# A change to a kernel

A Trainium2 kernel in raw Bass. Each change is traced through the code before it is run; then its result is given, and at the end why.

## The inputs

From the reference program:

~~~python
D_MODEL = 1024
BATCH = 1
SEQ = 128
DEPTH = 2
DEC_BATCH = 1
DEC_SEQ = 128
PAST_LEN = 128
GRID_W = 64
MIX_WIDTH = D_MODEL
DA_HEADS = 4
DA_QK = 64
DA_V = 2 * DA_QK
DA_WIDTH = DA_HEADS * DA_V
NA_HEADS = 4
NA_DIM = 64
NA_WIDTH = NA_HEADS * NA_DIM
NA_ROWS = 8
NA_COLS = 16
NA_QBLOCK = 16
NA_KBAND = 2 * NA_COLS
POOL_WINDOWS = (2, 4, 8, 16)
POOL_CH = 64
POOL_WIDTH = len(POOL_WINDOWS) * POOL_CH
IN_COLS = 3 * DA_WIDTH + 3 * NA_WIDTH + POOL_WIDTH
ROPE_THETA = 10000.0
Q_BLOCK = 128
N_EXPERTS = 64
TOP_K = 8
N_GROUPS = 8
TOPK_GROUPS = 4
EXPERT_DIM = 256
SHARED_DIM = 256
ROUTED_SCALE = 2.5
EPS = 1e-6
NEG = -1e30
kernel_name = 'hybrid_diffattn_natten_pool_moe_prefix_step'
_drawn_inputs = setup_inputs
def setup_inputs(seed: int = 0) -> dict:
    key = jax.random.key(seed)
    ks = iter(jax.random.split(key, 40))
    D = D_MODEL
    def nrm(shape, s):
        return jax.random.normal(next(ks), shape, jnp.float32) * s
    return {
        'x_prompt': nrm((BATCH, SEQ, D), 1.0),
        'x_sample': nrm((DEC_BATCH, DEC_SEQ, D), 1.0),
        'cache_diff_k': nrm((DEC_BATCH, DEPTH, PAST_LEN, DA_HEADS, 2 * DA_QK), 1.0),
        'cache_diff_v': nrm((DEC_BATCH, DEPTH, PAST_LEN, DA_HEADS, DA_V), 1.0),
        'cache_na_k': nrm((DEC_BATCH, DEPTH, PAST_LEN, NA_HEADS, NA_DIM), 1.0),
        'cache_na_v': nrm((DEC_BATCH, DEPTH, PAST_LEN, NA_HEADS, NA_DIM), 1.0),
        'c': nrm((DEC_BATCH, D), 1.0),
        'c_ctx': nrm((D,), 1.0),
        'w_ada': nrm((DEPTH, D, 6 * D), 0.5 * D ** -0.5),
        'b_ada': nrm((DEPTH, 6 * D), 0.02),
        'g_pre_mix': 1.0 + nrm((DEPTH, D), 0.02),
        'g_post_mix': 1.0 + nrm((DEPTH, D), 0.02),
        'g_pre_ffn': 1.0 + nrm((DEPTH, D), 0.02),
        'g_post_ffn': 1.0 + nrm((DEPTH, D), 0.02),
        'w_in': nrm((DEPTH, D, IN_COLS), D ** -0.5),
        'w_out': nrm((DEPTH, MIX_WIDTH, D), MIX_WIDTH ** -0.5),
        'diff_lambda': nrm((DEPTH, 4, DA_QK), 0.1),
        'g_diff': 1.0 + nrm((DEPTH, DA_V), 0.02),
        'na_bias': nrm((DEPTH, NA_HEADS, 2 * NA_ROWS - 1, 2 * NA_COLS - 1), 0.1),
        'pool_w': nrm((DEPTH, len(POOL_WINDOWS), POOL_CH, POOL_CH), POOL_CH ** -0.5),
        'pool_scale': 1.0 + nrm((DEPTH, POOL_WIDTH), 0.02),
        'w_router': nrm((DEPTH, D, N_EXPERTS), D ** -0.5),
        'b_router': nrm((DEPTH, N_EXPERTS), 0.01),
        'w_gate': nrm((DEPTH, N_EXPERTS, D, EXPERT_DIM), D ** -0.5),
        'w_up': nrm((DEPTH, N_EXPERTS, D, EXPERT_DIM), D ** -0.5),
        'w_down': nrm((DEPTH, N_EXPERTS, EXPERT_DIM, D), EXPERT_DIM ** -0.5),
        'ws_gate': nrm((DEPTH, D, SHARED_DIM), D ** -0.5),
        'ws_up': nrm((DEPTH, D, SHARED_DIM), D ** -0.5),
        'ws_down': nrm((DEPTH, SHARED_DIM, D), SHARED_DIM ** -0.5),
    }
def setup_inputs(seed=0):
    import zlib
    import numpy as np
    out = dict(_drawn_inputs(seed))
    spreads = {}
    factors = {'g_post_ffn': 3.71, 'na_bias': 5.89, 'pool_scale': 3.372}
    for name, (base, spread) in spreads.items():
        noise = np.random.default_rng([zlib.crc32(name.encode()), seed]).standard_normal(out[name].shape)
        drawn = base * np.exp(spread * noise) if base else spread * noise
        out[name] = __import__('jax').numpy.asarray(drawn.astype(out[name].dtype))
    for name, factor in factors.items():
        out[name] = (out[name] * factor).astype(out[name].dtype)
    return out
~~~

## The kernel

This version passes the check below. Parts that the changes do not touch are left out, as marked.

~~~python
import math
from contextlib import ExitStack
import numpy as np
import concourse.bass as bass
from concourse import mybir
D = 1024
DEPTH = 2
T = 128
NG = 2
PAST = 128
P = 128
KT = D // P
# ... lines 13 to 16 left out
NA_ROWS, NA_COLS, GRID_W = 8, 16, 64
# ... lines 18 to 20 left out
NA_AT = 3 * DA_W
POOL_AT = NA_AT + 3 * NA_W
N_EXP, F = 64, 256
FT = F // P
# ... lines 25 to 28 left out
HALF = 512
SLOTS = 64
PAIRS = N_EXP // 2
ROUNDS = NG * T // SLOTS
VISITS = PAIRS * ROUNDS
NULL = VISITS
BIG = 3e38
ADA = 6
ITEM = 12288
GU, DN = 4096, 8192
BLOCK, RING = 4096, 6
QUARTER = D // 4
BCAST = 4
# ... lines 42 to 63 left out
def const_layout():
    at, where = 0, {}
# ... lines 66 to 71 left out
def program(nc, io):
    f32, f32r, bf16, i32 = mybir.dt.float32, mybir.dt.float32r, mybir.dt.bfloat16, mybir.dt.int32
    ALU, ACT, AX = mybir.AluOpType, mybir.ActivationFunctionType, mybir.AxisListType
    where, n_const = const_layout()
    base = 16512
    cursor = [base]
    def sb(name, shape, dt=f32, at=None):
        size = int(np.prod(shape[1:])) * (2 if dt == bf16 else 4)
        size = (size + 31) // 32 * 32
        start = cursor[0] if at is None else at
        if at is None:
            cursor[0] += size
        assert start + size <= 229344, (name, start + size)
        return nc.alloc_sbuf_tensor_at(name, shape, dt, offset=start)
    W = sb("weights", [P, 2 * ITEM])
    Wr = sb("weights_split", [P, 2 * ITEM], f32r, at=base)
    x = sb("x", [P, NG, D])
    h = sb("h", [P, NG, D])
    hT = sb("hT", [P, KT, NG, T])
    probs = sb("probs", [P, 8, 2 * T], at=cursor[0] - 8192)
    hThi = sb("hT_high", [P, KT, NG, T], f32r, at=cursor[0] - 8192)
    mb = sb("mod_bcast", [P, 3, NG, D])
    rawv = sb("mod_raw", [P, ADA, QUARTER])
    modcol = sb("mod_cols", [P, 2, KT, NG])
    gd = sb("g_diff", [P, DEPTH, DA_V])
    lam4 = sb("lambda_rows", [P, DEPTH, 4, DA_QK])
    const = sb("const", [P, n_const])
    nlam = sb("minus_lambda", [P, DEPTH, 4])
    silu_c = sb("silu_c", [P, NG, KT])
    c_in = sb("c_in", [P, NG, KT])
    cb = sb("c_columns", [P, KT, NG, 16])
# ... lines 103 to 109 left out
    earlier = sb("earlier", [P, P], bf16)
    ones = sb("ones", [P, P], bf16)
# ... lines 112 to 114 left out
    shared_region = cursor[0]
    U = sb("U", [P, NG, IN_COLS])
# ... lines 117 to 123 left out
    hTfull = sb("hT_full", [P, KT, NG, T], at=qkT_at)
# ... lines 125 to 129 left out
    pscale = sb("pool_scale", [P, 4 * POOL_CH])
    sq = cdk[:, :]
    pooledT = cnk[:, :].rearrange("p (w t) -> p w t", w=2)
    wT = probs[:, 4:8, :].rearrange("p h (b q) -> p (h b) q", q=T)
# ... lines 134 to 139 stand in the diff
    xgT = sb("gathered", [P, 2, KT, P])
    pick = sb("pick", [P, 2, NG, 2 * SLOTS + 8], bf16)
    put = sb("put", [P, 2, NG * T], f32r)
    y_at = cursor[0]
    yhi = sb("y_hi", [P, D], f32r)
    ylo = sb("y_lo", [P, D], f32r)
    silu = sb("silu", [P, F])
    hid = sb("hidden", [P, F])
    hidT = sb("hiddenT", [P, FT, P])
    slot_gate = sb("slot_gate", [P, 2])
    RK = sb("slot_of", [P, NG, 2 * (VISITS + 1)])
    G3 = sb("gate_parts", [P, NG, N_EXP, 3], bf16)
    visits = sb("visits", [1, VISITS + 8], i32)
    n_visits = sb("n_visits", [1, 8], i32)
    shid = sb("shared_hidden", [P, NG, F], at=xgT_at)
# ... lines 155 to 161 stand in the diff
    found = sb("found", [P, NG, N_EXP])
    maskf = sb("chosen", [P, NG, N_EXP])
    maskb = sb("chosen16", [P, NG, N_EXP], bf16)
    gates = sb("gates", [P, NG, N_EXP])
    rk = sb("rank", [P, NG, N_EXP])
    t8 = sb("top8_of_group", [P, NG * N_EXP_GROUPS, 8])
    gsc = sb("group_score", [P, NG * N_EXP_GROUPS])
# ... lines 169 to 185 stand in the diff
    with ctx:
        PS = ctx.enter_context(nc.psum_tensor("PS", [P, 8, HALF], f32))
        def sem(name):
            return ctx.enter_context(nc.semaphore(name))
        x_in, const_in, c_loaded = sem("x_in"), sem("const_in"), sem("c_loaded")
        block_in = [sem(f"block_in{k}") for k in range(RING)]
        vec_in, small_in, router_in = sem("vec_in"), sem("small_in"), sem("router_in")
        kv_out, y_out = sem("kv_out"), sem("y_out")
        dve_step, act_step, pool_step = sem("dve_step"), sem("act_step"), sem("pool_step")
        c_silu, c_cols, consts16 = sem("c_silu"), sem("c_cols"), sem("consts16")
        ada_mm, mod_ready, bcast = sem("ada_mm"), sem("mod_ready"), sem("bcast")
        bc_mm, mc_mm, modcol_ready = sem("bc_mm"), sem("mc_mm"), sem("modcol_ready")
        full_a, full_d, lam_in = sem("full_a"), sem("full_d"), sem("lam_in")
        squares, rstd_ready, h_ready = sem("squares"), sem("rstd_ready"), sem("h_ready")
        tr_mm, hT_a, hT_d = sem("tr_mm"), sem("hT_a"), sem("hT_d")
        u_mm, u_a, u_d = sem("u_mm"), sem("u_a"), sem("u_d")
        lam_e_in, lam_e = sem("lam_e_in"), sem("lam_e")
        rope_done, ct_mm, ct_ready = sem("rope_done"), sem("ct_mm"), sem("ct_ready")
        qk_mm, qk_a, qk_d = sem("qk_mm"), sem("qk_a"), sem("qk_d")
        sd_mm, sd_max, sd_exp, comb_ready = sem("sd_mm"), sem("sd_max"), sem("sd_exp"), sem("comb_ready")
        wt_mm, wt_a, wt_d, pv_mm = sem("wt_mm"), sem("wt_a"), sem("wt_d"), sem("pv_mm")
        oa_sq, oa_ms, oa_rstd = sem("oa_sq"), sem("oa_ms"), sem("oa_rstd")
        pt_mm, pt_ready, pm_mm = sem("pt_mm"), sem("pt_ready"), sem("pm_mm")
        ns_mm, ns_max, ns_exp = sem("ns_mm"), sem("ns_max"), sem("ns_exp")
        nwt_mm, nwt_a, nwt_d, npv_mm, cat_done = sem("nwt_mm"), sem("nwt_a"), sem("nwt_d"), sem("npv_mm"), sem("cat_done")
        wo_mm, resid = sem("wo_mm"), sem("resid")
        w_high, w_low = sem("w_high"), sem("w_low")
        x_hi, x_rest, x_mid, x3_ready = sem("x_hi"), sem("x_rest"), sem("x_mid"), sem("x3_ready")
        rlog_mm, s_ready, mask_ready, rank_mm = sem("rlog_mm"), sem("s_ready"), sem("mask_ready"), sem("rank_mm")
        item_ready, item_mm, table_ready = sem("item_ready"), sem("item_mm"), sem("table_ready")
# ... lines 216 to 221 stand in the diff
        L = [{n: sem(f"{n}_{l}") for n in LOOP} for l in range(DEPTH)]
        block = ctx.enter_context(nc.Block())
        def rows(w):
            return w.rearrange("(p j) n -> p (j n)", p=P)
        def pair_at(l, buf):
            return (PAIR_AT[l] + 3 * buf) % RING * BLOCK
        def use_block(engine, layer, what):
            k = next(FIRST_BLOCK[l] + b.index(what) for l, b in enumerate(STATIC) if what in b and layer in (None, l))
            at = ring_of(k)
            engine.wait_ge(block_in[at], 16 * loads_of(k))
            return W[:, at * BLOCK:(at + 1) * BLOCK]
# ... lines 233 to 237 left out
        def block_done(engine, k):
# ... lines 239 to 251 left out
            elif what[0] == "shared_gu":
                engine.wait_ge(sh_mm, NG * (l + 1))
            else:
                engine.wait_ge(shd_mm, l + 1)
        def split_block(l, name, part):
            m = SPLIT.index((l, (name, part)))
            k = FIRST_BLOCK[l] + STATIC[l].index((name, part))
            at, hi = ring_of(k) * BLOCK, ring_of(k + 1) * BLOCK
            return m, k, W[:, at:at + BLOCK], Wr[:, at:at + BLOCK], Wr[:, hi:hi + BLOCK]
        def load_pair(sp, l, buf, expert, names=("w_gate", "w_up", "w_down")):
            at = pair_at(l, buf)
            gu = W[:, at:at + 2 * GU].rearrange("p (e g n) -> p e g n", e=2, g=2)
            dn = W[:, at + DN:at + ITEM].rearrange("p (e n) -> p e n", e=2)
            for name in names:
                dst, done = {"w_gate": (gu[:, :, 0, :], "gu_in"), "w_up": (gu[:, :, 1, :], "gu_in"), "w_down": (dn, "dn_in")}[name]
                src = io[name][l, bass.ds(expert, 2), :, :].rearrange("e (p j) n -> p e (j n)", p=P)
                sp.dma_start(dst, src).then_inc(L[l][f"{done}{buf}"], 16)
        @block.sync
        def _(sp):
# ... lines 271 to 275 left out
            for l in range(DEPTH):
                for m, what in enumerate(STATIC[l]):
                    k = FIRST_BLOCK[l] + m
                    at = ring_of(k)
# ... lines 280 to 289 left out
                    if what[0] == "ada":
                        src = [cols("w_ada", what[1], what[2] * D, D)[:, 4 * what[3]:4 * what[3] + 4, :]]
                    elif what[0] == "in":
                        src = [cols("w_in", l, what[1] * HALF, HALF, "(j p) n -> p j n")]
                    elif what[0] == "out":
                        src = [cols("w_out", l, what[1] * HALF, HALF, "(j p) n -> p j n")]
                    elif what[0] == "shared_gu":
                        src = [cols("ws_gate", l, 0, F), cols("ws_up", l, 0, F)]
                    else:
                        src = [cols("ws_down", l, 0, D)]
# ... lines 300 to 311 left out
                count = sp.value_load(n_visits[0:1, 0:1], min_val=PAIRS, max_val=VISITS)
                with sp.Fori(2, count, 2) as i:
                    for b in range(2):
                        visit = sp.value_load(visits[0:1, bass.ds(i + b, 1)], min_val=0, max_val=NULL)
# ... lines 316 to 328 left out
        def _(pool):
# ... lines 330 to 333 left out
            def step(ins):
                ins.then_inc(pool_step, 1)
                steps[0] += 1
# ... lines 337 to 354 left out
            for l in range(DEPTH):
                def small(dst, src):
                    pool.dma_start(dst, src).then_inc(small_in, 16)
# ... lines 358 to 366 left out
                pool.dma_start(wr[:, :, :], rows(io["w_router"][l]).rearrange("p (j e) -> p j e", j=KT)).then_inc(router_in, 16)
# ... lines 368 to 384 left out
                step(nc.gpsimd.tensor_tensor(qk5[:, :, :, 0, :], qk5[:, :, :, 0, :], tmp5[:, :, :, 0, :], ALU.subtract))
                step(nc.gpsimd.tensor_tensor(qk5[:, :, :, 1, :], qk5[:, :, :, 1, :], tmp5[:, :, :, 1, :], ALU.add))
                idle()
                pool.sem_inc(rope_done, 1)
                pool.wait_ge(u_a, 5 * (l + 1))
                for name, at, n in (("new_diff_k", DA_W, DA_W), ("new_diff_v", 2 * DA_W, DA_W),
                                    ("new_na_k", NA_AT + NA_W, NA_W), ("new_na_v", NA_AT + 2 * NA_W, NA_W)):
                    pool.dma_start(io[name][0, l].rearrange("t h d -> t (h d)"), U[:, 0, at:at + n]).then_inc(kv_out, 16)
                root_of_heads(NG * l + 1)
# ... lines 394 to 399 stand in the diff
        @block.tensor
        def _(pe):
            mm = nc.tensor.matmul
            def transpose_rows(g, banks, by="t (j p) -> t j p"):
                for j in range(KT):
                    src = h[:, g, :].rearrange(by, j=KT)[:, j, :]
                    last = nc.tensor.transpose(PS[:, banks + j // 4, (j % 4) * P:(j % 4 + 1) * P], src, ident)
                last.then_inc(tr_mm, 1)
# ... lines 408 to 410 left out
            def attention(l, g):
                n = NG * l + g + 1
                K = T * (1 + g)
# ... lines 414 to 417 left out
                for k in range(12):
                    if k < 8:
                        src = U[:, g, k * P:(k + 1) * P]
                    else:
                        src = U[:, g, NA_AT + (k - 8) * P:NA_AT + (k - 7) * P]
# ... lines 423 to 494 left out
            def spread(l, i, banks):
                m = VECTORS.index(("ada", l, i, 0)) // 2
                pe.wait_ge(mod_ready, m + 1)
                row = ADA * l + i
                for g in range(NG):
                    one = C["pick32"][:, 16 * g + row:16 * g + row + 1]
                    for q in range(4):
                        rs_ = slice(32 * q, 32 * q + 32)
                        last = mm(PS[:, banks[q], g * QUARTER:(g + 1) * QUARTER], one[rs_, :].to_broadcast([32, P]),
                                  rawv[rs_, i, :], start=True, stop=True)
                last.then_inc(bc_mm, 1)
# ... lines 506 to 559 left out
            for l in range(DEPTH):
                S = L[l]
                if l:
                    pe.wait_ge(resid, 2 * NG * l)
# ... lines 564 to 576 left out
                for k in range(6):
                    src = cdk[:, k * P:(k + 1) * P] if k < 4 else cnk[:, (k - 4) * P:(k - 3) * P]
# ... lines 579 to 586 left out
                def spread_first(is_low, is_last):
                    if is_low:
                        pe.wait_ge(mod_ready, last_in[7])
                        spread(l, 2, (0, 1, 2, 7))
                    elif is_last:
                        pe.wait_ge(bcast, BCAST * (4 * l + 1))
                        spread(l, 3, (0, 1, 2, 7))
                def spread_next(is_low, is_last):
                    if is_low:
                        pe.wait_ge(bcast, BCAST * (4 * l + 2))
                        spread(l, 4, (0, 1, 2, 7))
                for n in range(2):
                    split_product(l, "out", n, 3 * l + 1, [5 + n, 3 + n], wo_mm, (spread_first, spread_next)[n])
# ... lines 600 to 648 stand in the diff
                        for g in range(NG):
                            for part in range(3):
                                last = mm(PS[:, 5 + half, j * P:(j + 1) * P], x3[:, g, part, jj, :], pick[:, u % 2, g, 0:P],
                                          start=(g, part) == (0, 0), stop=(g, part) == (1, 2), skip_group_check=True)
                    last.then_inc(S["ga_mm"], 1)
                def scatter_prep(u):
                    for g in range(NG):
                        nc.tensor.transpose(PS[:, 4, 64 * g:64 * (g + 1)].bitcast(bf16), pick[:, u % 2, g, 0:P], ident16[:, :])
                    for g in range(NG):
                        last = mm(PS[:, 4, 128:134], pick[:, u % 2, g, 0:P], pick[:, u % 2, g, P:P + 6],
# ... lines 659 to 675 left out
                def visit(i, b):
# ... lines 677 to 682 left out
                    pe.wait_ge(S["ylo_done"], i * 2 + (2 * b + 2))
# ... lines 684 to 686 left out
                    for j in range(FT):
                        src = hid[:, :].rearrange("t (p j) -> t j p", j=FT)[:, j, :]
# ... lines 689 to 696 left out
                    w = W[:, pair_at(l, b) + DN:pair_at(l, b) + ITEM].rearrange("p (e j n) -> p e j n", e=2, j=FT)
                    for n, bank in enumerate((6, 5)):
                        for j in range(FT):
                            for e in range(2):
                                last = mm(PS[64 * e:64 * e + 64, bank, :], hidT[:, j, 64 * e:64 * e + 64],
                                          w[:, e, j, n * HALF:(n + 1) * HALF], start=j == 0, stop=j == FT - 1,
# ... lines 703 to 715 stand in the diff
                pe.wait_ge(S["ylo_done"], count * 2 + 2)
                scatter(1)
                pe.wait_ge(S["sc_mm"], count + 1)
                mm(PS[0:1, 7, 0:1], ident[:, 0:1], ident[:, 0:1], start=True, stop=True).then_inc(acc_done, 1)
        @block.scalar
        def _(act):
            run = nc.scalar.activation
            def rows_out(r):
                for g in range(NG):
                    act.wait_ge(tr_mm, NG * r + g + 1)
                    run(hT[:, 0:4, g, :], PS[:, 2 * g, :].rearrange("p (j t) -> p j t", j=4), ACT.Copy).then_inc(hT_a, 1)
            def high_rows(r):
                for g in range(NG):
                    act.wait_ge(tr_mm, NG * r + g + 1)
# ... lines 730 to 732 left out
            def modulated_rows(l):
                act.wait_ge(modcol_ready, l + 1)
                for g in range(NG):
                    act.wait_ge(tr_mm, NG * 3 * l + g + 1)
# ... lines 737 to 743 left out
                    run(hThi[:, 4:8, g, :], hTfull[:, 4:8, g, :], ACT.Copy).then_inc(hT_a, 1)
            def spread_out(l, i, slot, banks):
                act.wait_ge(bc_mm, 4 * l + i - 1)
                for q in range(4):
                    run(mb[:, slot, :, q * QUARTER:(q + 1) * QUARTER],
                        PS[:, banks[q], :].rearrange("p (g n) -> p g n", g=NG), ACT.Copy).then_inc(bcast, 1)
            def high_weights(l, name, part):
# ... lines 751 to 754 left out
                run(hi, w, ACT.Copy).then_inc(w_high, 1)
            def norm_squares(src, ready=None, count=0):
                for g in range(NG):
                    if ready is not None:
                        act.wait_ge(ready, count + g + 1)
                    run(h[:, g, :], src(g), ACT.Square, scale=D ** -0.5, accum_out=ss[:, g:g + 1]).then_inc(squares, 1)
            def attention(l, g):
# ... lines 762 to 771 left out
                for k in range(8):
                    src = PS[:, 3 + k // 4, (k % 4) * K:(k % 4 + 1) * K] if g == 0 else PS[:, 3 + k // 2, (k % 2) * K:(k % 2 + 1) * K]
# ... lines 774 to 778 left out
                for k in range(NA_H):
                    src = PS[:, 5 + k // 2, (k % 2) * K:(k % 2 + 1) * K]
# ... lines 781 to 784 left out
                run(sq, PS[:, 2, :], ACT.Square).then_inc(oa_sq, 1)
                act.wait_ge(nwt_mm, n)
                run(wT[:, 0:4, :], PS[:, 3, :].rearrange("p (k t) -> p k t", k=4), ACT.Copy).then_inc(nwt_a, 1)
            act.wait_ge(c_loaded, 32)
            run(silu_c[:, :, :], c_in[:, :, :], ACT.Silu).then_inc(c_silu, 1)
            for l in range(DEPTH):
# ... lines 791 to 796 left out
                if l == 0:
                    act.wait_ge(lam_e_in, 1)
                    run(nlam[:, :, 2:4], nlam[:, :, 2:4], ACT.Exp).then_inc(lam_e, 1)
# ... lines 800 to 805 left out
                for n in range(5):
                    act.wait_ge(u_mm, 10 * l + 2 * n + 1)
                    run(U[:, 0, n * HALF:(n + 1) * HALF], PS[:, (4 + 2 * n) % 8, :], ACT.Copy).then_inc(u_a, 1)
# ... lines 809 to 812 left out
                run(cacheT[:, 4:6, :], PS[:, 7, 0:256].rearrange("p (k t) -> p k t", k=2), ACT.Copy).then_inc(ct_ready, 1)
# ... lines 814 to 817 left out
                high_weights(l, "out", 1)
                spread_out(l, 2, 2, (0, 1, 2, 7))
                spread_out(l, 3, 0, (0, 1, 2, 7))
                spread_out(l, 4, 1, (0, 1, 2, 7))
# ... lines 822 to 850 stand in the diff
                        run(silu[:, :], PS[:, 4, 0:F], ACT.Silu).then_inc(S["silu_done"], 1)
                        act.wait_ge(S["ga_mm"], i * 2 + (2 * b + 3))
                        run(*gathered(1 - b, 0), ACT.Copy).then_inc(S["xg_a"], 1)
                        act.wait_ge(S["ht_mm"], i + (b + 1))
                        run(hidT[:, :, :], PS[:, 7, 0:F].rearrange("p (j s) -> p j s", j=FT), ACT.Copy).then_inc(S["hidT_done"], 1)
                        for n, bank in enumerate((6, 5)):
                            act.wait_ge(S["down_mm"], i * 2 + (2 * b + n + 1))
                            run(yhi[:, n * HALF:(n + 1) * HALF], PS[:, bank, :], ACT.Copy).then_inc(S["yhi_done"], 1)
# ... lines 859 to 861 left out
        def _(dve):
            v = nc.vector
            steps = [0]
            def step(ins):
                ins.then_inc(dve_step, 1)
                steps[0] += 1
            def settled():
                dve.wait_ge(dve_step, steps[0])
            def rows_out(r):
                for g in range(NG):
                    dve.wait_ge(tr_mm, NG * r + g + 1)
                    v.tensor_copy(hT[:, 4:8, g, :], PS[:, 2 * g + 1, :].rearrange("p (j t) -> p j t", j=4)).then_inc(hT_d, 1)
# ... lines 874 to 881 left out
            def low_weights(l, name, part):
                m, _, w, lo, hi = split_block(l, name, part)
                dve.wait_ge(w_high, m + 1)
                v.tensor_tensor(lo, w, hi.bitcast(f32), ALU.subtract).then_inc(w_low, 1)
# ... lines 886 to 904 left out
            def modulated_rows(l):
                dve.wait_ge(mc_mm, l + 1)
                for i in range(2):
                    at = PS[:, 4, 2 * i * P:2 * (i + 1) * P].rearrange("p (b q g c) -> p q b g c", b=2, q=4, g=NG)
# ... lines 909 to 923 left out
            def pre_norm(q, bcasts):
                for g in range(NG):
                    dve.wait_ge(rstd_ready, NG * q + g + 1)
                    dve.wait_ge(bcast, bcasts)
                    step(v.scalar_tensor_tensor(h[:, g, :], x[:, g, :], rstd[:, g:g + 1], mb[:, 1, g, :], ALU.mult, ALU.mult))
                    settled()
                    v.tensor_tensor(h[:, g, :], h[:, g, :], mb[:, 0, g, :], ALU.add).then_inc(h_ready, 1)
# ... lines 931 to 937 left out
            def attention(l, g):
# ... lines 939 to 1000 left out
                v.tensor_tensor(o, PS[:, 5, 0:256].rearrange("p (par k d) -> p par k d", par=2, d=NA_DIM),
                                rr[:, 0:4].rearrange("p (par k) -> p par k", par=2).unsqueeze(3).to_broadcast([P, 2, 2, NA_DIM]),
                                ALU.mult).then_inc(cat_done, 1)
            dve.wait_ge(c_silu, 1)
            v.tensor_copy(cb[:, :, :, :],
                          silu_c[:, :, :].rearrange("p g j -> p j g").unsqueeze(3).to_broadcast([P, KT, NG, 16])).then_inc(c_cols, 1)
            dve.wait_ge(const_in, 16)
            v.tensor_copy(earlier[:, :], C["earlier"]).then_inc(consts16, 1)
            v.tensor_copy(ident16[:, :], ident).then_inc(consts16, 1)
            v.memset(ones[:, :], 1.0).then_inc(consts16, 1)
# ... lines 1011 to 1029 left out
            for l in range(DEPTH):
# ... lines 1031 to 1035 left out
                for n in range(5):
                    if n < 4:
                        low_weights(l, "in", n + 1)
                    dve.wait_ge(u_mm, 10 * l + 2 * n + 2)
                    v.tensor_copy(U[:, 1, n * HALF:(n + 1) * HALF], PS[:, (5 + 2 * n) % 8, :]).then_inc(u_d, 1)
                attention(l, 0)
                attention(l, 1)
                low_rows(3 * l + 1)
# ... lines 1044 to 1052 stand in the diff
                dve.wait_ge(s_ready, l + 1)
                step(v.tensor_tensor(sel[:, :, :], s_[:, :, :], brt[:, :].unsqueeze(1).to_broadcast([P, NG, N_EXP]), ALU.add))
                settled()
                sel8 = sel[:, :, :].rearrange("p g (a b) -> p (g a) b", b=8)
# ... lines 1057 to 1059 left out
                step(v.tensor_tensor(gsc[:, :], t8[:, :, 0], t8[:, :, 1], ALU.add))
# ... lines 1061 to 1088 left out
                step(v.tensor_scalar(maskf[:, :, :], found[:, :, :], BIG / 2, None, ALU.is_ge))
                settled()
                v.tensor_copy(maskb[:, :, :], maskf[:, :, :]).then_inc(mask_ready, 1)
                step(v.tensor_tensor(gates[:, :, :], maskf[:, :, :], s_[:, :, :], ALU.mult))
                settled()
                step(v.tensor_reduce(wsum[:, 0:2], gates[:, :, :], AX.X, ALU.add))
                settled()
                step(v.reciprocal(wsum[:, 2:4], wsum[:, 0:2]))
# ... lines 1097 to 1159 stand in the diff
                    v.tensor_tensor(pick[:, u % 2, :, 0:P].rearrange("p g (e s) -> p g e s", e=2), iota, slots, ALU.is_equal)
                    pair = visit & (PAIRS - 1)
                    v.tensor_copy(pick[:, u % 2, :, P:P + 6],
                                  G3[:, :, :, :].rearrange("p g e k -> p g (e k)")[:, :, bass.ds(pair * 6, 6)]).then_inc(S["picked"], 1)
                def slots_of(u):
                    v.tensor_copy(put[:, u % 2, :].rearrange("p (g t) -> p g t", g=NG),
                                  PS[:, 4, 0:128].rearrange("p (g t) -> p g t", g=NG).bitcast(bf16))
                    for e in range(2):
# ... lines 1168 to 1176 stand in the diff
                v.tensor_copy(xgT[:, 0, 4:8, :], PS[:, 6, :].rearrange("p (j s) -> p j s", j=4)).then_inc(S["xg_d"], 1)
                with dve.Fori(0, count, 2) as i:
                    for b in range(2):
                        visit = dve.value_load(visits[0:1, bass.ds(i + (b + 2), 1)], min_val=0, max_val=NULL)
                        dve.wait_ge(S["silu_done"], i + (b + 1))
                        dve.wait_ge(S["slots_done"], i + (b + 1))
                        v.scalar_tensor_tensor(hid[:, :], PS[:, 4, F:2 * F], slot_gate[:, b:b + 1], silu[:, :], ALU.mult, ALU.mult)\
# ... lines 1184 to 1189 left out
                        for n, bank in enumerate((6, 5)):
                            dve.wait_ge(S["yhi_done"], i * 2 + (2 * b + n + 1))
                            cols = slice(n * HALF, (n + 1) * HALF)
                            v.tensor_tensor(ylo[:, cols], PS[:, bank, :], yhi[:, cols].bitcast(f32), ALU.subtract).then_inc(S["ylo_done"], 1)
# ... lines 1194 to 1200 left out
def constants():
    where, n = const_layout()
    out = np.zeros((P, n), np.float32)
    def put(name, a):
        at, m = where[name]
# ... lines 1206 to 1209 left out
    pos = np.stack([t // GRID_W, t % GRID_W], -1).astype(np.float32)
# ... lines 1211 to 1227 left out
def bias_grid(na_bias):
# ... lines 1229 to 1231 left out
    inside = (c[None, :] >= start[:, None]) & (c[None, :] < start[:, None] + NA_COLS)
# ... lines 1233 to 1237 left out
def kernel(**inputs):
# ... lines 1239 to 1253 left out
    io = {k: nc.dram_tensor(f"in_{k}", v.shape, mybir.dt.from_np(v.dtype), kind="ExternalInput").ap() for k, v in arrays.items()}
    for name, shape in OUTPUTS:
        io[name] = nc.dram_tensor(f"out_{name}", shape, mybir.dt.float32, kind="ExternalOutput").ap()
# ... lines 1257 to 1259 left out
~~~

## The check

Each version is built for the chip and then run in the instruction-level simulator with its race detector on. The run must end, and the outputs must be finite and agree with the reference within bounds. A version can fail by a data race, a semaphore race, a deadlock, NaN or inf, wrong values, a read of memory that it has not written, or a refusal by the build. The simulator fills memory that was never written with NaN and refuses most reads of bytes that still belong to an earlier tile. The race detector takes semaphore waits and drains, with what follows from them, as order. Queue order serves between TensorE's matmuls and transposes, except in the row-tile case below; on another engine it does not order a compute instruction's write after an earlier compute instruction's read, whatever the distance. It also counts as data races, when nothing orders them, two engines on one PSUM bank and 32-partition quadrant, reads included; two matmuls from different row tiles of one tiling mode into one bank and quadrant; and two Pool instructions in which different Q7 cores both read or both write the same 16 partitions, the cores being counted from each operand's start partition. A wait on an engine's compute instruction covers its earlier compute instructions. Most reads of SBUF or PSUM bytes last written under another tensor's name are refused, padding included.

## Change 1, to the kernel above

~~~diff
--- before.py
+++ after.py
@@ -134,6 +134,7 @@
     def comb_of(g):
         K = T * (1 + g)
         return U[:, g, 0:DA_H * K].rearrange("p (h k) -> p h k", h=DA_H)
+    phase_end = cursor[0]
     cursor[0] = shared_region
     x3 = sb("x_parts", [P, NG, 3, KT, P], bf16)
     xgT_at = cursor[0]
@@ -155,7 +156,17 @@
     ssilu = sb("shared_sigmoid", [P, NG, F], at=xgT_at + 2048)
     shT = sb("shared_hiddenT", [P, NG, FT, T], at=xgT_at + 4096)
     experts_end = cursor[0]
-    cursor[0] = y_at
+    cursor[0] = xgT_at + 6144
+    cmp2 = sb("cmp2", [P, NG, 8, 8])
+    nmx = sb("pair_count", [P, PAIRS])
+    act_ = sb("active", [P, VISITS])
+    assert cursor[0] <= xgT_at + 8192
+    cursor[0] = max(experts_end, shared_region)
+    incl = sb("active_sum", [P, VISITS])
+    pos = sb("position", [P, VISITS])
+    item = sb("item", [P, 4])
+    wsum = sb("gate_sum", [P, 4])
+    cursor[0] = max(cursor[0], phase_end)
     s_ = sb("scores", [P, NG, N_EXP])
     sel = sb("sel", [P, NG, N_EXP])
     selm = sb("sel_masked", [P, NG, N_EXP])
@@ -169,17 +180,6 @@
     gm = sb("group_mask", [P, NG * N_EXP_GROUPS])
     top8 = sb("top8", [P, NG, 8])
     cmp1 = sb("cmp1", [P, NG, 8, 8])
-    assert cursor[0] <= y_at + 8192
-    cursor[0] = xgT_at + 6144
-    cmp2 = sb("cmp2", [P, NG, 8, 8])
-    nmx = sb("pair_count", [P, PAIRS])
-    act_ = sb("active", [P, VISITS])
-    assert cursor[0] <= xgT_at + 8192
-    cursor[0] = max(experts_end, shared_region)
-    incl = sb("active_sum", [P, VISITS])
-    pos = sb("position", [P, VISITS])
-    item = sb("item", [P, 4])
-    wsum = sb("gate_sum", [P, 4])
     C = {k: const[:, a:a + n] for k, (a, n) in where.items()}
     ident = C["ident"]
     ctx = ExitStack()
@@ -216,6 +216,7 @@
         sh_mm, sh_silu, sh_hid, sht_mm, shT_ready = sem("sh_mm"), sem("sh_silu"), sem("sh_hid"), sem("sht_mm"), sem("shT_ready")
         sp_passed = sem("sp_passed")
         shd_mm, acc_done = sem("shd_mm"), sem("acc_done")
+        cleared = sem("cleared")
         LOOP = ("picked", "ga_mm", "xg_a", "xg_d", "gu_mm", "silu_done", "hid_done", "ht_mm", "hidT_done",
                 "put_mm", "slots_done", "down_mm", "yhi_done", "ylo_done", "sc_mm",
                 "gu_in0", "gu_in1", "dn_in0", "dn_in1")
@@ -394,6 +395,19 @@
                 root_of_heads(NG * l + 2)
                 root(4 * l + 1)
                 root(4 * l + 2)
+                nc.gpsimd.memset(yhi[:, :].bitcast(f32), 0.0)
+                nc.gpsimd.memset(ylo[:, :].bitcast(f32), 0.0)
+                nc.gpsimd.memset(put[:, 1, :].bitcast(f32), 0.0)
+                nc.gpsimd.memset(slot_gate[:, :], 0.0).then_inc(cleared, 1)
+                for g in range(NG):
+                    blocks = h[:, g, :].rearrange("t (p j) -> t j p", j=KT)
+                    pool.wait_ge(tr_mm, NG * (3 * l + 2) + g + 1)
+                    pool.wait_ge(x_hi, NG * l + g + 1)
+                    nc.gpsimd.tensor_tensor(blocks, blocks, x3[:, g, 0, :, :], ALU.subtract).then_inc(x_rest, 1)
+                for g in range(NG):
+                    blocks = h[:, g, :].rearrange("t (p j) -> t j p", j=KT)
+                    pool.wait_ge(x_mid, NG * l + g + 1)
+                    nc.gpsimd.tensor_tensor(x3[:, g, 2, :, :], blocks, x3[:, g, 1, :, :], ALU.subtract).then_inc(x3_ready, 1)
                 root(4 * l + 3)
                 if l + 1 < DEPTH:
                     root(4 * l + 4)
@@ -600,49 +614,55 @@
                 pe.wait_ge(bcast, BCAST * (4 * l + 3))
                 modulation(l, ADA_AFTER_OUT[l], (7,))
                 assert not pending[l]
+                pe.wait_ge(resid, NG * (2 * l + 1))
+                pe.wait_ge(mod_ready, started[0])
+                spread(l, 5, (4, 5, 6, 7))
                 for g in range(NG):
                     pe.wait_ge(h_ready, NG * (2 * l + 1) + g + 1)
                     transpose_rows(g, 2 * g, "t (p j) -> t j p")
                 hT_wait(3 * l + 2, 0)
                 hT_wait(3 * l + 2, 1)
                 pe.wait_ge(router_in, 32 * (l + 1))
-                pe.wait_ge(mod_ready, started[0])
+                pe.wait_ge(bcast, BCAST * (4 * l + 4))
                 for g in range(NG):
                     for j in range(KT):
                         last = mm(PS[:, 7, g * N_EXP:(g + 1) * N_EXP], hT[:, j, g, :], wr[:, j, :], start=j == 0, stop=j == KT - 1)
                 last.then_inc(rlog_mm, 1)
-                spread(l, 5, (0, 1, 2, 3))
+                def ranks():
+                    pe.wait_ge(mask_ready, l + 1)
+                    mm(PS[:, 7, 128:192], earlier[:, :], maskb[:, 0, :], start=True, stop=True)
+                    mm(PS[:, 7, 192:256], earlier[:, :], maskb[:, 1, :], start=True, stop=False)
+                    mm(PS[:, 7, 192:256], ones[:, :], maskb[:, 0, :], start=False, stop=True)
+                    mm(PS[:, 7, 256:320], ones[:, :], maskb[:, 0, :], start=True, stop=False)
+                    mm(PS[:, 7, 256:320], ones[:, :], maskb[:, 1, :], start=False, stop=True).then_inc(rank_mm, 1)
+                def items():
+                    pe.wait_ge(item_ready, l + 1)
+                    mm(PS[0:1, 7, 320:448], item[:, 0:1], ident, start=True, stop=True).then_inc(item_mm, 1)
                 wsg = use_block(pe, l, ("shared_gu",)).rearrange("p (g j n) -> p g j n", g=2, j=KT)
-                for g in range(NG):
+                for g, (inside, at) in enumerate(((ranks, 6), (items, 5))):
                     for j in range(KT):
-                        last = mm(PS[:, 4 + g, :].rearrange("p (a n) -> p a n", a=2), hT[:, j, g, :], wsg[:, :, j, :],
-                                  start=j == 0, stop=j == KT - 1)
-                    last.then_inc(sh_mm, 1)
-                    if g == 0:
-                        pe.wait_ge(mask_ready, l + 1)
-                        mm(PS[:, 7, 128:192], earlier[:, :], maskb[:, 0, :], start=True, stop=True)
-                        mm(PS[:, 7, 192:256], earlier[:, :], maskb[:, 1, :], start=True, stop=False)
-                        mm(PS[:, 7, 192:256], ones[:, :], maskb[:, 0, :], start=False, stop=True)
-                        mm(PS[:, 7, 256:320], ones[:, :], maskb[:, 0, :], start=True, stop=False)
-                        mm(PS[:, 7, 256:320], ones[:, :], maskb[:, 1, :], start=False, stop=True).then_inc(rank_mm, 1)
-                pe.wait_ge(sh_hid, NG * (l + 1))
-                for g in range(NG):
-                    for j in range(FT):
-                        src = shid[:, g, :].rearrange("t (p j) -> t j p", j=FT)[:, j, :]
-                        last = nc.tensor.transpose(PS[:, 6, (2 * g + j) * P:(2 * g + j + 1) * P], src, ident)
-                last.then_inc(sht_mm, 1)
-                pe.wait_ge(item_ready, l + 1)
-                mm(PS[0:1, 7, 320:448], item[:, 0:1], ident, start=True, stop=True).then_inc(item_mm, 1)
-                pe.wait_ge(shT_ready, l + 1)
-                pe.wait_ge(bcast, BCAST * (4 * l + 4))
-                wsd = use_block(pe, l, ("shared_dn",))
-                for g in range(NG):
-                    for n in range(2):
+                        last = mm(PS[:, 2 + g, :].rearrange("p (a n) -> p a n", a=2), hT[:, j, g, :], wsg[:, :, j, :],
+                                  start=j == 0, stop=j == KT - 1, skip_group_check=True)
+                        if j == KT - 1:
+                            last.then_inc(sh_mm, 1)
+                        if j == at:
+                            inside()
+                def shared_down():
+                    pe.wait_ge(sh_hid, NG * (l + 1))
+                    for g in range(NG):
                         for j in range(FT):
-                            last = mm(PS[:, 2 * g + n, :], shT[:, g, j, :],
-                                      wsd[:, j * D + n * HALF:j * D + (n + 1) * HALF],
-                                      start=j == 0, stop=j == FT - 1, skip_group_check=True)
-                last.then_inc(shd_mm, 1)
+                            src = shid[:, g, :].rearrange("t (p j) -> t j p", j=FT)[:, j, :]
+                            last = nc.tensor.transpose(PS[:, 1, (2 * g + j) * P:(2 * g + j + 1) * P], src, ident)
+                    last.then_inc(sht_mm, 1)
+                    pe.wait_ge(shT_ready, l + 1)
+                    wsd = use_block(pe, l, ("shared_dn",))
+                    for g in range(NG):
+                        for n in range(2):
+                            for j in range(FT):
+                                last = mm(PS[:, 2 * g + n, :], shT[:, g, j, :],
+                                          wsd[:, j * D + n * HALF:j * D + (n + 1) * HALF],
+                                          start=j == 0, stop=j == FT - 1, skip_group_check=True)
+                    last.then_inc(shd_mm, 1)
                 def gather(u, half):
                     for j in range(4):
                         jj = 4 * half + j
@@ -703,13 +723,14 @@
                                           skip_group_check=True)
                         last.then_inc(S["down_mm"], 1)
                 pe.wait_ge(x3_ready, NG * (l + 1))
-                pe.wait_ge(table_ready, l + 1)
-                pe.wait_ge(shT_ready, l + 1)
-                count = pe.value_load(n_visits[0:1, 0:1], min_val=PAIRS, max_val=VISITS)
                 pe.wait_ge(S["picked"], 1)
                 for half in range(2):
                     gather(0, half)
                 scatter_prep(0)
+                shared_down()
+                pe.wait_ge(cleared, l + 1)
+                pe.wait_ge(table_ready, l + 1)
+                count = pe.value_load(n_visits[0:1, 0:1], min_val=PAIRS, max_val=VISITS)
                 with pe.Fori(0, count, 2) as i:
                     for b in range(2):
                         visit(i, b)
@@ -822,29 +843,31 @@
                 act.wait_ge(wo_mm, 2 * NG * (l + 1))
                 norm_squares(lambda g: PS[:, 5 - 2 * g:7 - 2 * g, :].rearrange("p a n -> p (a n)"))
                 norm_squares(lambda g: x[:, g, :], resid, 2 * NG * l)
+                spread_out(l, 5, 2, (4, 5, 6, 7))
                 rows_out(3 * l + 2)
+                act.wait_ge(kv_out, 64 * (l + 1))
+                for g in range(NG):
+                    run(x3[:, g, 0, :, :], h[:, g, :].rearrange("t (p j) -> t j p", j=KT), ACT.Copy).then_inc(x_hi, 1)
+                def middle(g):
+                    act.wait_ge(x_rest, NG * l + g + 1)
+                    run(x3[:, g, 1, :, :], h[:, g, :].rearrange("t (p j) -> t j p", j=KT), ACT.Copy).then_inc(x_mid, 1)
                 act.wait_ge(rlog_mm, l + 1)
                 run(s_[:, :, :], PS[:, 7, 0:NG * N_EXP].rearrange("p (g e) -> p g e", g=NG), ACT.Sigmoid).then_inc(s_ready, 1)
-                act.wait_ge(kv_out, 64 * (l + 1))
-                for g in range(NG):
-                    run(x3[:, g, 0, :, :], h[:, g, :].rearrange("t (p j) -> t j p", j=KT), ACT.Copy).then_inc(x_hi, 1)
-                spread_out(l, 5, 2, (0, 1, 2, 3))
+                for g in range(NG):
+                    middle(g)
                 for g in range(NG):
                     act.wait_ge(sh_mm, NG * l + g + 1)
-                    run(ssilu[:, g, :], PS[:, 4 + g, 0:F], ACT.Sigmoid).then_inc(sh_silu, 1)
-                for g in range(NG):
-                    act.wait_ge(x_rest, NG * l + g + 1)
-                    run(x3[:, g, 1, :, :], h[:, g, :].rearrange("t (p j) -> t j p", j=KT), ACT.Copy).then_inc(x_mid, 1)
-                act.wait_ge(sht_mm, l + 1)
-                run(shT[:, :, :, :], PS[:, 6, :].rearrange("p (g j t) -> p g j t", g=NG, j=FT), ACT.Copy).then_inc(shT_ready, 1)
+                    run(ssilu[:, g, :], PS[:, 2 + g, 0:F], ACT.Sigmoid).then_inc(sh_silu, 1)
                 def gathered(b, half):
                     return xgT[:, b, 4 * half:4 * half + 4, :], PS[:, 5 + half, :].rearrange("p (j s) -> p j s", j=4)
-                act.wait_ge(table_ready, l + 1)
                 run(silu[:, 0:P], ident, ACT.Silu).then_inc(act_step, 1)
                 act.wait_ge(act_step, l + 1)
-                count = act.value_load(n_visits[0:1, 0:1], min_val=PAIRS, max_val=VISITS)
                 act.wait_ge(S["ga_mm"], 1)
                 run(*gathered(0, 0), ACT.Copy).then_inc(S["xg_a"], 1)
+                act.wait_ge(sht_mm, l + 1)
+                run(shT[:, :, :, :], PS[:, 1, :].rearrange("p (g j t) -> p g j t", g=NG, j=FT), ACT.Copy).then_inc(shT_ready, 1)
+                act.wait_ge(table_ready, l + 1)
+                count = act.value_load(n_visits[0:1, 0:1], min_val=PAIRS, max_val=VISITS)
                 with act.Fori(0, count, 2) as i:
                     for b in range(2):
                         act.wait_ge(S["gu_mm"], i + (b + 1))
@@ -1044,9 +1067,9 @@
                 for n in range(2):
                     low_weights(l, "out", n)
                 post_norm(4 * l + 1, lambda g: PS[:, 5 - 2 * g:7 - 2 * g, :].rearrange("p a n -> p (a n)"), BCAST * (4 * l + 1))
-                pre_norm(4 * l + 2, BCAST * (4 * l + 3))
                 if ADA_AFTER_OUT[l] > 0:
                     finish_vector(7)
+                pre_norm(4 * l + 2, BCAST * (4 * l + 3))
                 rows_out(3 * l + 2)
                 dve.wait_ge(kv_out, 64 * (l + 1))
                 dve.wait_ge(router_in, 32 * (l + 1))
@@ -1097,63 +1120,47 @@
                 settled()
                 for g in range(NG):
                     step(v.tensor_scalar(gates[:, g, :], gates[:, g, :], wsum[:, 2 + g:3 + g], ROUTED_SCALE, ALU.mult, ALU.mult))
+                def shared_hidden(g):
+                    dve.wait_ge(sh_silu, NG * l + g + 1)
+                    step(v.tensor_tensor(ssilu[:, g, :], PS[:, 2 + g, 0:F], ssilu[:, g, :], ALU.mult))
+                    settled()
+                    v.tensor_tensor(shid[:, g, :], PS[:, 2 + g, F:2 * F], ssilu[:, g, :], ALU.mult).then_inc(sh_hid, 1)
+                dve.wait_ge(rank_mm, l + 1)
+                step(v.scalar_tensor_tensor(rk[:, :, :], PS[:, 7, 128:256].rearrange("p (g e) -> p g e", g=NG), 1000.0,
+                                            maskf[:, :, :], ALU.add, ALU.mult))
+                step(v.tensor_reduce(nmx[:, :], PS[:, 7, 256:320].rearrange("p (a b) -> p a b", b=2), AX.X, ALU.max))
+                step(v.memset(RK[:, :, 2 * VISITS:], -1000.0))
+                settled()
+                for r in range(ROUNDS):
+                    step(v.tensor_scalar(RK[:, :, r * N_EXP:(r + 1) * N_EXP], rk[:, :, :], -1000.0 - SLOTS * r, None, ALU.add))
+                    step(v.tensor_scalar(act_[:, r * PAIRS:(r + 1) * PAIRS], nmx[:, :], SLOTS * r - 0.5, None, ALU.is_gt))
+                settled()
+                step(v.tensor_tensor_scan(incl[:, :], ones[:, :], act_[:, :], 0.0, ALU.mult, ALU.add))
+                settled()
+                step(v.tensor_tensor(pos[:, :], incl[:, :], act_[:, :], ALU.subtract))
+                settled()
+                step(v.scalar_tensor_tensor(pos[:, :], pos[:, :], C["row"], act_[:, :], ALU.is_equal, ALU.mult))
+                step(v.tensor_scalar(item[:, 1:2], C["row"], incl[:, VISITS - 1:VISITS], float(NULL), ALU.is_ge, ALU.mult))
+                settled()
+                step(v.tensor_tensor(pos[:, :], pos[:, :], C["visit"], ALU.mult))
+                settled()
+                step(v.tensor_reduce(item[:, 2:3], pos[:, :], AX.X, ALU.add))
+                settled()
+                v.tensor_tensor(item[:, 0:1], item[:, 1:2], item[:, 2:3], ALU.add).then_inc(item_ready, 1)
+                step(v.tensor_scalar(n_visits[0:1, 0:1], incl[0:1, VISITS - 1:VISITS], 1.0, None, ALU.add))
+                settled()
+                step(v.tensor_scalar(n_visits[0:1, 0:1], n_visits[0:1, 0:1], 1, 1, ALU.logical_shift_right, ALU.logical_shift_left))
+                step(v.memset(visits[0:1, VISITS:], NULL))
+                shared_hidden(0)
                 for part in range(3):
                     settled()
                     step(v.tensor_copy(G3[:, :, :, part], gates[:, :, :]))
                     if part < 2:
                         settled()
                         step(v.tensor_tensor(gates[:, :, :], gates[:, :, :], G3[:, :, :, part], ALU.subtract))
-                for g in range(NG):
-                    dve.wait_ge(x_hi, NG * l + g + 1)
-                    blocks = h[:, g, :].rearrange("t (p j) -> t j p", j=KT)
-                    v.tensor_tensor(blocks, blocks, x3[:, g, 0, :, :], ALU.subtract).then_inc(x_rest, 1)
-                def shared_hidden(g):
-                    dve.wait_ge(sh_silu, NG * l + g + 1)
-                    step(v.tensor_tensor(ssilu[:, g, :], PS[:, 4 + g, 0:F], ssilu[:, g, :], ALU.mult))
-                    settled()
-                    v.tensor_tensor(shid[:, g, :], PS[:, 4 + g, F:2 * F], ssilu[:, g, :], ALU.mult).then_inc(sh_hid, 1)
-                shared_hidden(0)
-                dve.wait_ge(rank_mm, l + 1)
-                step(v.scalar_tensor_tensor(rk[:, :, :], PS[:, 7, 128:256].rearrange("p (g e) -> p g e", g=NG), 1000.0,
-                                            maskf[:, :, :], ALU.add, ALU.mult))
-                step(v.tensor_reduce(nmx[:, :], PS[:, 7, 256:320].rearrange("p (a b) -> p a b", b=2), AX.X, ALU.max))
-                step(v.memset(RK[:, :, 2 * VISITS:], -1000.0))
-                settled()
-                for r in range(ROUNDS):
-                    step(v.tensor_scalar(RK[:, :, r * N_EXP:(r + 1) * N_EXP], rk[:, :, :], -1000.0 - SLOTS * r, None, ALU.add))
-                    step(v.tensor_scalar(act_[:, r * PAIRS:(r + 1) * PAIRS], nmx[:, :], SLOTS * r - 0.5, None, ALU.is_gt))
-                settled()
-                step(v.tensor_tensor_scan(incl[:, :], ones[:, :], act_[:, :], 0.0, ALU.mult, ALU.add))
-                settled()
-                step(v.tensor_tensor(pos[:, :], incl[:, :], act_[:, :], ALU.subtract))
-                settled()
-                step(v.scalar_tensor_tensor(pos[:, :], pos[:, :], C["row"], act_[:, :], ALU.is_equal, ALU.mult))
-                step(v.tensor_scalar(item[:, 1:2], C["row"], incl[:, VISITS - 1:VISITS], float(NULL), ALU.is_ge, ALU.mult))
-                settled()
-                step(v.tensor_tensor(pos[:, :], pos[:, :], C["visit"], ALU.mult))
-                settled()
-                step(v.tensor_reduce(item[:, 2:3], pos[:, :], AX.X, ALU.add))
-                settled()
-                v.tensor_tensor(item[:, 0:1], item[:, 1:2], item[:, 2:3], ALU.add).then_inc(item_ready, 1)
-                shared_hidden(1)
-                for g in range(NG):
-                    dve.wait_ge(x_mid, NG * l + g + 1)
-                    blocks = h[:, g, :].rearrange("t (p j) -> t j p", j=KT)
-                    v.tensor_tensor(x3[:, g, 2, :, :], blocks, x3[:, g, 1, :, :], ALU.subtract).then_inc(x3_ready, 1)
-                step(v.tensor_scalar(n_visits[0:1, 0:1], incl[0:1, VISITS - 1:VISITS], 1.0, None, ALU.add))
-                settled()
-                step(v.tensor_scalar(n_visits[0:1, 0:1], n_visits[0:1, 0:1], 1, 1, ALU.logical_shift_right, ALU.logical_shift_left))
-                step(v.memset(visits[0:1, VISITS:], NULL))
-                step(v.memset(yhi[:, :].bitcast(f32), 0.0))
-                step(v.memset(put[:, 1, :].bitcast(f32), 0.0))
-                step(v.memset(slot_gate[:, :], 0.0))
-                settled()
-                for n in range(2):
-                    v.memset(ylo[:, n * HALF:(n + 1) * HALF].bitcast(f32), 0.0).then_inc(S["ylo_done"], 1)
+                settled()
                 dve.wait_ge(item_mm, l + 1)
                 step(v.tensor_copy(visits[0:1, 0:VISITS], PS[0:1, 7, 320:448]))
-                settled()
-                v.sem_inc(table_ready, 1)
                 def choose(u, visit):
                     slots = RK[:, :, bass.ds(visit * 2, 2)].unsqueeze(3).to_broadcast([P, NG, 2, SLOTS])
                     iota = C["slot"].unsqueeze(1).unsqueeze(1).to_broadcast([P, NG, 2, SLOTS])
@@ -1168,9 +1175,15 @@
                         last = v.tensor_reduce(slot_gate[64 * e:64 * e + 64, u % 2:u % 2 + 1],
                                                PS[64 * e:64 * e + 64, 4, 128 + 3 * e:131 + 3 * e], AX.X, ALU.add)
                     last.then_inc(S["slots_done"], 1)
+                choose(0, 0)
+                settled()
+                v.sem_inc(table_ready, 1)
+                shared_hidden(1)
                 count = dve.value_load(n_visits[0:1, 0:1], min_val=PAIRS, max_val=VISITS)
-                choose(0, 0)
                 choose(1, 1)
+                dve.wait_ge(cleared, l + 1)
+                for n in range(2):
+                    v.sem_inc(S["ylo_done"], 1)
                 dve.wait_ge(S["put_mm"], 1)
                 slots_of(0)
                 dve.wait_ge(S["ga_mm"], 2)
~~~

### Trace

1. Hunks in order.
- Layout: `phase_end` is recorded. `cmp2`, `nmx`, `act_`, `incl`, `pos`, `item`, `wsum` keep their bases. `s_`, `sel` and the other router scratch move from `y_at` to past `phase_end`.
- Semaphore `cleared` is added.
- Pool: clears `yhi`, `ylo`, `put[:, 1]`, `slot_gate`; takes over the `x_rest` and `x3_ready` subtractions.
- PE: `spread(l, 5)` moves to banks 4-7, before the row transposes. The shared gate/up product goes to banks 2 and 3, with `ranks` and `items` inside it. Shared transposes go to bank 1. `shared_down` moves behind `gather(0, ·)` and `scatter_prep(0)`. The `table_ready` wait and count load move later; the early `shT_ready` wait before the gather is gone.
- ACT: `spread_out(5)` and the x3 copies move earlier. `gathered(0, 0)` now precedes the `sht_mm` wait and the `shT` copy.
- DVE: `finish_vector` goes before `pre_norm`. `shared_hidden(0)` goes after `item_ready` and the `n_visits` steps, `choose(0, 0)` before `table_ready`, `shared_hidden(1)` after it. The clears become two `sem_inc` on `ylo_done` after `cleared`.

2. Layout bytes relative to `xgT_at`. `xgT` is [P, 2, 8, 128] f32, or 8192 bytes: buffer 0 is 0-4096 and buffer 1 is 4096-8192. `shid` is 2·256·4 = 2048 bytes at 0-2048, with g = 1 at 1024-2048. `ssilu` is at 2048-4096, `shT` at 4096-6144. `cmp2` (512), `nmx` (128) and `act_` (512) end at 7296, inside the assert. The scratch past `phase_end` adds a few KiB; constants and attention buffers are left out, so the SBUF total cannot be formed.

3. Are the Pool clears legal and placed after the old users of those bytes? They are SBUF memsets, through fp32 views, of the tensors' own names. They follow `root(4 * l + 2)`, whose body is left out; its input squares are issued after the `resid` wait on ACT. No printed line shows an earlier hazard. `cleared` is raised by the last memset, and a wait on it covers the three before it. PE and DVE both wait `cleared >= l + 1`, so later uses follow the clears.

4. x3 chain, l = 0. Can Pool overwrite `h` while PE or ACT still reads it? Pool waits `tr_mm` 5 and 6 for the transposes and `x_hi` 1 and 2 for the high copy. ACT's middle copy waits `x_rest`, and Pool's last subtraction waits `x_mid`. PE waits `x3_ready >= 2`. The Pool operands are all SBUF, as a PSUM-less engine needs. This chain is ordered.

5. PSUM. Spread 5 writes banks 4-7 after `resid >= NG * (2 * l + 1)`, meaning post_norm has finished reading its banks; the router product in bank 7 waits `bcast >= BCAST * (4 * l + 4)`. Banks 2 and 3 receive the shared product only after both `hT_wait`s. `ranks` waits `mask_ready`, which descends from `s_ready`, so ACT has finished reading bank 7. `items` waits `item_ready`, raised after DVE's bank 7 reads. Pausing an accumulation in bank 2 or 3 is harmless because the inserted products write bank 7 and the Trainium skill confines a `first_mm` clear to the output's bank. These close.

6. Is there a wait cycle? PE stops at j = 6 of g = 0 for `mask_ready`, which needs only the router scores. It stops at j = 5 of g = 1 for `item_ready`, issued by DVE before `shared_hidden(0)`. `shared_hidden(0)` needs `sh_mm` 1, raised at j = 7 of g = 0, before `items`. `choose(0, 0)` raises `picked` to 1, which lets PE gather; `ga_mm` 1 lets ACT copy; `sh_hid` 2 lets PE enter the transposes; `sht_mm` lets ACT write `shT`. No cycle appears.

7. Moved ACT write against `shid`. `run(*gathered(0, 0), ACT.Copy)` writes `xgT[:, 0, 0:4, :]`, 4·128·4 = 2048 bytes at 0-2048: exactly all of `shid`. Does anything make it wait until `shid` is finished with? Previously ACT waited `sht_mm` first, so the shared transposes had read `shid`. Now its gate is `act.wait_ge(S["ga_mm"], 1)`, with `sht_mm` after it.

8. What does `ga_mm` 1 imply? It is raised by the last matmul of `gather(0, 0)`, which follows PE's waits on `x3_ready` and `picked >= 1`. `picked` 1 is the end of `choose(0, 0)`. DVE's earlier `shared_hidden(0)` is therefore covered. `shared_hidden(1)` comes after `choose(0, 0)`, `settled()` and `v.sem_inc(table_ready, 1)`: its last instruction writes `shid[:, 1, :]`, bytes 1024-2048. Its waits are `sh_silu` 2, raised by ACT before the gathered copy, and its own steps. Neither direction orders this DVE write with the ACT write.

9. Could another ACT wait cover it? The only waits between the `ssilu` activations and the copy are `act_step` (ACT's own) and `ga_mm` 1. PE does not wait `sh_hid` before the gather; that wait is inside `shared_down`, called after `scatter_prep(0)`. So nothing closes the suspicion.

10. The PE reader has the same problem. In `shared_down`, the transposes read `shid` after `gather(0, 1)`, `scatter_prep(0)` and `sh_hid >= 2`. They follow `ga_mm` 1 on PE, but do not wait for `xg_a`, nor does ACT wait for them. ACT's copy is released 24 matmuls of half 1 before these transposes, so it probably lands first, and the transposes would then read bytes last written as `gathered`. That would also be a wrong shared expert result.

11. The neighbouring overlaps. DVE's copy into `xgT[:, 0, 4:8]` (bytes 2048-4096, `ssilu`) follows `shared_hidden(1)` on DVE, and that function's own wait between its two instructions does not cover the last `ssilu` read. The later `put_mm` 1 wait may reach it through PE's `sh_hid` wait; the full `visit` and scatter lines are left out. `shT` at 4096-6144 lies in buffer 1, filled in the visit loop, after PE's `shared_down`. These do not alter the finding.

12. Ranking. The ACT copy over `shid` is unordered both with DVE's write of `shid[:, 1]` and with PE's transposes, on every schedule and already at layer 0. The conflict with DVE's write is met when the second of the two writes runs, probably before the transposes reach the overwritten bytes. The forecast is a data race on SBUF.

Verdict before the run: it fails with a data race (chance of passing: 4 in 100).

### Result

The version failed with a data race.

~~~text
RaceCondition: Single-core race (core 0)
WRITE(gathered_91) without proper synchronization with prior op READ(shared_hidden_104) which is PE instruction #929, but this WRITE is only synchronized with PE instructions through #900.
Prior Instruction I-1653 :  PE Matmult wait:S[sh_hid]>=2 out=[dt.float32@PS_set+512:[[4096, 128], [1, 128]]] in=[dt.float32@const_61_set:[[1157, 128], [1, 128]], dt.float32@shared_hidden_104_set:[[512, 128], [2, 128]]] start_tensor_calc=True stop_tensor_calc=True is_transpose=True tile_size=(128, 128) tile_position=(0, 0) 
Current Instruction I-3190 : ACT Activation wait:S[ga_mm_0]>=1 out=[dt.float32@gathered_91_set:[[2048, 128], [1, 512]]] in=[dt.float32@PS_set+2560:[[4096, 128], [1, 512]], 0, 1, 0] func=ActivationFunctionType.Copy  update:S[xg_a_0]++1
~~~

## Trying a fix

Steps 7 and 10 found this fault. The Activation is `gathered(0, 0)`, released by `ga_mm_0` >= 1 and so synchronized with PE only through #900. It overwrites `shared_hidden_104`, which transpose #929 reads. The same slip mends in DVE's `xgT[:, 0, 4:8]` write, unordered after its own `ssilu` read.

~~~diff
--- before.py
+++ after.py
@@ -863,8 +863,8 @@
                 run(silu[:, 0:P], ident, ACT.Silu).then_inc(act_step, 1)
                 act.wait_ge(act_step, l + 1)
+                act.wait_ge(sht_mm, l + 1)
+                run(shT[:, :, :, :], PS[:, 1, :].rearrange("p (g j t) -> p g j t", g=NG, j=FT), ACT.Copy).then_inc(shT_ready, 1)
                 act.wait_ge(S["ga_mm"], 1)
                 run(*gathered(0, 0), ACT.Copy).then_inc(S["xg_a"], 1)
-                act.wait_ge(sht_mm, l + 1)
-                run(shT[:, :, :, :], PS[:, 1, :].rearrange("p (g j t) -> p g j t", g=NG, j=FT), ACT.Copy).then_inc(shT_ready, 1)
                 act.wait_ge(table_ready, l + 1)
                 count = act.value_load(n_visits[0:1, 0:1], min_val=PAIRS, max_val=VISITS)
@@ -1188,4 +1188,5 @@
                 slots_of(0)
                 dve.wait_ge(S["ga_mm"], 2)
+                dve.wait_ge(sh_hid, NG * (l + 1))
                 v.tensor_copy(xgT[:, 0, 4:8, :], PS[:, 6, :].rearrange("p (j s) -> p j s", j=4)).then_inc(S["xg_d"], 1)
                 with dve.Fori(0, count, 2) as i:
~~~

The `sht_mm` wait puts ACT's write after both the transposes and, through PE's `sh_hid` wait, DVE's `shid` writes. The new DVE wait covers its last `ssilu` read. No cycle arises: `shared_down` needs only `sh_hid` and `shT_ready`, neither of which needs the gathered copy. No space or count changes. The remaining risk is a second hazard in the moved Pool clears or the left-out visit lines, which the first stop may have hidden. Chance of passing: 85 in 100.

The patched version passed the check.

The run confirms that the patched version passes; it was not run on a chip. Moving the `sht_mm` wait and `shT` copy first cures the fault. It gives up ACT's early `gathered(0, 0)` copy; placing `shid` outside `xgT` could keep that if SBUF has the room, which the printed lines do not settle.

"unordered after its own `ssilu` read" guesses at left-out lines that raise `put_mm`, which the try does not say. No run tested the DVE hunk alone, so its need is unproven. The try's "`shared_down` needs only `sh_hid` and `shT_ready`" leaves out the `block_in` wait in `use_block`, whose load rests partly on left-out lines; the run ended, so no deadlock came of it.

## Why change 1 failed

The check's rule decides: two engines' accesses to the same SBUF bytes, one of them a write, need an order from semaphore waits or drains. Before the change, ACT's `sht_mm` wait preceded the copy, and PE transposed `shid` before gathering. A chip can be harmed: the Trainium skill's architecture page calls unsynchronised access to the same memory a real hazard, and an early copy would replace `shid` before PE reads it.

The trace in hindsight. Steps 7 to 9 decided it: 2048 equal bytes, and `ga_mm` 1 saying nothing of the transposes. Step 10 found the reported pair, but "so it probably lands first" is false for this run: the message has the PE read as the prior operation and ACT's write as current. Step 12's "probably before the transposes reach the overwritten bytes" is likewise wrong: ACT's write came after the read by the first of them. The DVE pair is unordered in the printed lines, but the message does not name it.

Step 11's "may reach it through PE's `sh_hid` wait" rested on left-out lines. `scatter_prep(0)`, whose output `slots_of(0)` reads after `put_mm` 1, stands before that wait, so if that call raises `put_mm`, the wait does not reach the last `ssilu` read. The patched version orders the DVE pair through PE's `sh_hid` wait and `sht_mm`, and the `ssilu` overlap through DVE's own `sh_hid` wait. Steps 2 and 3 left space and Pool bodies open.

To carry over. When a change moves a consumer behind work whose output shares its input's bytes, compare the byte ranges of the aliased buffers and check that the overwriting access is ordered after that consumer, directly or through other waits; a wait on an earlier instruction of the consumer's queue does not give that order.
